# A change to a kernel

A Trainium2 kernel in raw Bass. Each change is traced through the code before it is run; then its result is given, and at the end why.

## The inputs

From the reference program:

~~~python
D_MODEL = 1024
BATCH = 1
SEQ = 512
DEPTH = 1
N_ATTN_HEADS = 8
HEAD_DIM = 64
ATTN_WIDTH = N_ATTN_HEADS * HEAD_DIM
POOL_WIDTH = D_MODEL - ATTN_WIDTH
POOL_WINDOWS = (2, 4, 8, 16)
N_POOL_GROUPS = len(POOL_WINDOWS)
POOL_GROUP = POOL_WIDTH // N_POOL_GROUPS
IN_WIDTH = 3 * ATTN_WIDTH + POOL_WIDTH
MOBA_BLOCK = 256
MOBA_TOPK = 3
QUERY_CHUNK = 32
D_FF = 4 * D_MODEL
EPS = 1e-6
N_MEM = 256
R_HEAD = 64
R_HEADS = D_MODEL // R_HEAD
R_WIDTH = R_HEADS * R_HEAD
R_LORA_W = 64
R_LORA_A = 64
R_LORA_G = 160
LNX_EPS = 64e-5
N_HEADS = 16
N_KV = 4
N_HG = N_HEADS // N_KV
CMP_BLOCK = 32
CMP_STRIDE = 16
CMP_HIDDEN = 256
SEL_BLOCK = 64
SEL_TOPK = 16
WINDOW = 512
Q_BLOCK = 32
FORCE_SCORE = 1e4
REL_BUCKETS = 32
REL_MAX_DIST = 128
CA_HEADS = 4
CA_HEAD_DIM = D_MODEL // CA_HEADS
D_FF_2 = 2816
CONV_W = 3
NORM_EPS = 1e-6
QK_EPS = 1e-6
RWKV_COLS = 3 * R_WIDTH + R_LORA_W + R_LORA_A + R_LORA_G
NSA_KV = N_KV * HEAD_DIM
GATE_COLS = 2 * D_MODEL
_drawn_inputs = setup_inputs
def setup_inputs(seed=0):
    out = dict(first_inputs(seed))
    for name, value in second_inputs(seed + 1).items():
        if name != "x":
            out[name + "_2"] = value
    return out
def setup_inputs(seed=0):
    import zlib
    import numpy as np
    out = dict(_drawn_inputs(seed))
    spreads = {}
    factors = {'norm_mix': 3.377,
     'pool_scale': 4.211,
     'norm_mlp': 2.721,
     'rel_bias_2': 195.312,
     'norm_mix_2': 4.297,
     'rwkv_w2_2': 4.836,
     'rwkv_a0_2': 4.141,
     'rwkv_kk_2': 44.296,
     'rwkv_ka_2': 5.61,
     'rwkv_lnx_w_2': 64.0,
     'rwkv_lnx_b_2': 64.0,
     'nsa_q_gain_2': 26.073,
     'nsa_k_gain_2': 26.021,
     'cmp_pe_k_2': 8.0,
     'cmp_pe_v_2': 26.664,
     'norm_cross_2': 8.0,
     'norm_mem_2': 8.0,
     'ca_q_gain_2': 8.0,
     'ca_k_gain_2': 8.0,
     'norm_ffn_2': 28.702,
     'ffn_conv_b_2': 38.498}
    for name, (base, spread) in spreads.items():
        noise = np.random.default_rng([zlib.crc32(name.encode()), seed]).standard_normal(out[name].shape)
        drawn = base * np.exp(spread * noise) if base else spread * noise
        out[name] = __import__('jax').numpy.asarray(drawn.astype(out[name].dtype))
    for name, factor in factors.items():
        out[name] = (out[name] * factor).astype(out[name].dtype)
    return out
~~~

## The kernel

This version passes the check below. Parts that the changes do not touch are left out, as marked.

~~~python
from contextlib import ExitStack
import concourse.bass as bass
import numpy as np
from concourse import mybir
F32 = mybir.dt.float32
F32R = mybir.dt.float32r
ACT = mybir.ActivationFunctionType
ALU = mybir.AluOpType
AX = mybir.AxisListType
P = 128
S = 512
D = 1024
DT_ = D // P
# ... lines 14 to 21 left out
NKV = 4
# ... lines 23 to 44 left out
def constants():
# ... lines 46 to 49 left out
    parts = {
# ... lines 51 to 53 left out
        "head_mean": (p // HD == c // HD) / HD,
# ... lines 55 to 81 left out
VECS = {}
def vec_columns():
    at = 0
    for name, n in (("norm_mix", 8), ("norm_mlp", 8), ("norm_final", 8), ("pool_scale", 4), ("norm_mix_2", 8),
                    ("mu", 27), ("w0", 8), ("a0", 8), ("k_k", 8), ("k_a", 8), ("r_k", 8), ("lnx_w", 8), ("lnx_b", 8),
                    ("norm_cross", 8), ("norm_mem", 8), ("norm_ffn", 8), ("conv", 3 * FT2), ("conv_b", FT2),
                    ("ca_q_gain", 2), ("ca_k_gain", 2), ("q_gain", 1), ("k_gain", 3), ("pe_k", 32), ("pe_v", 32)):
# ... lines 89 to 92 left out
class Core:
# ... lines 94 to 146 left out
        self.xn_ready = sem("xn_ready")
# ... lines 148 to 171 left out
    def wait_acc_full(self, eng, t):
        eng.wait_ge(self.acc_full, t + 1)
# ... lines 174 to 207 left out
    def split_product(self, pe, out, units, src, wait=False, m=P):
# ... lines 209 to 225 left out
    def vec(self, name, i=0, lo=0, hi=P):
        c = VECS[name] + i
        return self.vecs[lo:hi, c:c + 1]
# ... lines 229 to 270 left out
class Norm(Stage):
    def __init__(self, k, src, dst, gain, wait_src, n=S, source=None, apart=False):
# ... lines 273 to 281 left out
        self.ready0 = k.reserve("xn", DT_)
    def wait_dst(self, pe, j):
        pe.wait_ge(self.k.xn_ready, self.ready0 + j + 1)
# ... lines 285 to 324 left out
    def vector(self, dve):
# ... lines 326 to 329 left out
        for j in range(DT_):
            dve.scalar_tensor_tensor(self.dst[:, j, :], self.src[:, j, :], k.vec(self.gain, j), r,
                                     ALU.mult, ALU.mult).then_inc(k.xn_ready, 1)
class DeferredNorm(Stage):
# ... lines 334 to 352 left out
    def high(self, act, j):
        self.wait_src(act, j)
        act.activation(self.hi[:, j, :], self.x[:, j, :], ACT.Copy, scale=self.k.vec(self.gain, j)).then_inc(
# ... lines 356 to 361 left out
    def tile_vector(self, dve, j):
        self.wait_hi(dve, j)
        dve.scalar_tensor_tensor(self.lo[:, j, :], self.x[:, j, :], self.k.vec(self.gain, j), self.hi[:, j, :].bitcast(F32),
# ... lines 365 to 408 left out
class Normalized(Stage):
    def __init__(self, k, src, dst, gain, root, beside):
        super().__init__(k)
        self.src, self.dst, self.gain, self.root = src, dst, gain, root
        beside.norm = self
        self.ready0 = k.reserve("xn", DT_)
    def wait_dst(self, eng, j):
        eng.wait_ge(self.k.xn_ready, self.ready0 + j + 1)
    def tile_scalar(self, act, j):
        pass
    def tile_vector(self, dve, j):
        dve.scalar_tensor_tensor(self.dst[:, j, :], self.src[:, j, :], self.k.vec(self.gain, j), self.root,
# ... lines 421 to 423 left out
class TwinNorm(Stage):
# ... lines 425 to 440 left out
    def tile_scalar(self, act, j):
# ... lines 442 to 446 left out
        for b in range(2):
            if j >= 2:
                act.wait_ge(k.square_used, self.used0 + 2 * (j - 2) + b + 1)
            act.activation(k.square[:, b if j else 2 + b, :], self.x[:, j, :], ACT.Square,
                           scale=k.vec(self.gain, j) if b else 1.0).then_inc(k.square_ready, 1)
# ... lines 452 to 496 left out
class NormBeside(Stage):
    def __init__(self, k, host, src, dst, gain, wait_src, n):
        super().__init__(k)
        host.beside = self
# ... lines 501 to 505 left out
        self.ready0 = k.reserve("xn", DT_)
    def wait_dst(self, eng, j):
        eng.wait_ge(self.k.xn_ready, self.ready0 + j + 1)
# ... lines 509 to 539 left out
    def vector_step(self, dve, i):
# ... lines 541 to 550 left out
        for j in range(DT_) if i == 5 else ():
            dve.scalar_tensor_tensor(self.dst[:, j, :], self.src[:, j, :], k.vec(self.gain, j), r, ALU.mult,
# ... lines 553 to 559 left out
        self.ts, self.us = [], []
# ... lines 561 to 603 left out
class SplitTiles(Stage):
    def __init__(self, k, name, src, hi, lo, wait_src, alone=False, lo_free=None, hosted=False):
# ... lines 606 to 608 left out
        self.tiles = src.shape[1]
# ... lines 610 to 615 left out
    def scalar(self, act):
        for j in range(0 if self.hosted else self.tiles):
# ... lines 618 to 625 left out
    def gpsimd(self, pool):
        if self.lo_free:
            self.lo_free(pool)
        for j in range(0, self.tiles, 1 if self.alone else 2):
            self.rest(pool, j)
    def vector(self, dve):
        if self.lo_free:
            self.lo_free(dve)
        for j in range(1, self.tiles, 2):
# ... lines 635 to 639 left out
        self.ts, self.us = [], []
# ... lines 641 to 684 left out
class SplitProject(SplitStage):
    def __init__(self, k, outs, src, drains, groups=1, wait=True, after=None, deferred=False):
        super().__init__(k, after)
        self.src, self.drains, self.wait, self.norm, self.deferred = src, drains, wait, None, deferred
        self.beside = None
        for _ in range(outs):
            self.take(groups=groups)
    def tensor(self, pe):
        k = self.k
        for i, t in enumerate(self.ts):
# ... lines 695 to 698 left out
            if self.beside is not None:
                self.beside.tensor_step(pe, i)
    def run(self, eng, name, convert):
        self.convert_first(eng, convert)
        for i, t in enumerate(self.ts):
# ... lines 704 to 728 left out
            if self.beside is not None:
                if name == "scalar":
                    self.beside.scalar_step(eng, i)
                else:
                    self.beside.vector_step(eng, i)
# ... lines 734 to 751 left out
        act.activation(dst, k.acc(t), ACT.Copy, scale=gain).then_inc(k.acc_drained[t % NA], 1)
# ... lines 753 to 828 left out
class Pool(Stage):
# ... lines 830 to 832 left out
        self.ts = [k.take_acc() for _ in range(4)]
# ... lines 834 to 865 left out
    def scalar(self, act):
        k = self.k
        act.wait_ge(k.vec_loaded, 16)
        for g, t in enumerate(self.ts):
            k.wait_acc_full(act, t)
            act.activation(self.cat[:, 4 + g, :], k.acc(t), ACT.Copy, scale=k.vec("pool_scale", g)).then_inc(
# ... lines 872 to 1108 left out
        self.ts = [k.take_aux() for _ in range(4)]
# ... lines 1110 to 1160 left out
class ProjectNorm(Stage):
    def __init__(self, k, outs, src, wait_src, raw, dst, gain, mean, span=1, n=S, eps=EPS, beside=None):
# ... lines 1163 to 1165 left out
        self.ts, self.us, self.mt, self.roots, self.beside = [], [], [], [], beside
        self.begin = self.hosted = None
        for i in range(outs + 1):
# ... lines 1169 to 1172 left out
            if i == 0 and beside is not None:
                beside.move_mean()
# ... lines 1175 to 1178 left out
        self.ready0 = k.reserve("xn", outs)
    def wait_dst(self, eng, i):
        eng.wait_ge(self.k.xn_ready, self.ready0 + i + 1)
    def tensor(self, pe):
        k = self.k
        for i in range(self.outs + 1):
# ... lines 1185 to 1193 left out
            if i == 0 and self.beside is not None:
                self.beside.mean(pe)
# ... lines 1196 to 1204 left out
    def scalar(self, act):
        k = self.k
        k.act_tables(act, LN_EXP)
        for i in range(self.outs + 1):
            if i < self.outs:
# ... lines 1210 to 1214 left out
                if i == 0 and self.beside is not None:
                    act.wait_ge(k.square_used, self.beside.used0 + DT_ - 1)
# ... lines 1217 to 1222 left out
            if i == 0 and self.beside is not None:
                self.beside.root.guess(act)
# ... lines 1225 to 1244 left out
        self.ts = [k.take_acc() for _ in range(2)]
# ... lines 1246 to 1286 left out
class SplitProjectNorm(SplitStage):
    def __init__(self, k, outs, src, raw, dst, gain, mean, span=1, after=None, ahead=None, beside=None, filler=None):
        super().__init__(k, after)
        self.outs, self.src, self.raw, self.dst, self.gain, self.mean, self.span = outs, src, raw, dst, gain, mean, span
        self.mt, self.roots, self.ahead, self.beside = [], [], len(ahead.us) if ahead else 0, beside
        self.filler = filler
        for i in range(outs + 1):
            if i < self.ahead:
                self.ts.append(k.take_acc())
                self.us.append([ahead.us[i]])
                k.bind_split(ahead.us[i], self.ts[i])
            elif i < outs:
                self.take()
            if i == self.ahead and beside is not None:
                beside.take_last_weights()
# ... lines 1302 to 1307 left out
        self.ready0 = k.reserve("xn", outs)
    def wait_dst(self, eng, i):
        eng.wait_ge(self.k.xn_ready, self.ready0 + i + 1)
    def tensor(self, pe):
        k = self.k
        for i in range(self.outs + 1):
# ... lines 1314 to 1327 left out
            if self.beside is not None:
                self.beside.tensor_step(pe, i)
    def convert_second(self, eng, convert):
        if not self.ahead:
            self.convert_first(eng, convert)
            self.convert_next(eng, convert, 0)
    def scalar(self, act):
# ... lines 1335 to 1337 left out
        for i in range(self.outs + 1):
# ... lines 1339 to 1353 left out
            if self.beside is not None:
                self.beside.scalar_step(act, i)
    def vector(self, dve):
        k = self.k
        self.convert_second(dve, k.convert_lo)
        for i in range(self.outs + 1):
# ... lines 1360 to 1370 left out
            if self.beside is not None:
                self.beside.vector_step(dve, i)
# ... lines 1373 to 1403 left out
class Blocks(Stage):
    def __init__(self, k, host, src, raw_ready, staged, closed):
        super().__init__(k)
        host.beside = self
# ... lines 1408 to 1438 left out
class Compress(Stage):
# ... lines 1440 to 1490 left out
    def tensor_step(self, pe, i):
# ... lines 1492 to 1520 left out
        if i == 2:
            k.open_aux(pe, self.mt)
            pe.wait_ge(self.scalar_done, 3)
            pe.matmul(k.aux(self.mt)[:, 0:124], k.const("head_mean"), self.key_norm[:, 0, :], start=True,
# ... lines 1525 to 1547 left out
    def vector_step(self, dve, i):
# ... lines 1549 to 1553 left out
        if i == 4:
# ... lines 1555 to 1558 left out
            dve.scalar_tensor_tensor(self.keys, self.keys_raw, k.vec("k_gain", 0), r, ALU.mult, ALU.mult).then_inc(
# ... lines 1560 to 1563 left out
class Spread(Stage):
    def __init__(self, k, src, dst, waits):
        super().__init__(k)
        self.src, self.dst, self.waits = src, dst, waits
        self.done = k.sem("keys_spread")
    def gpsimd(self, pool):
        for b in range(2):
            for g in range(NKV):
                self.waits[b](pool, g // 2)
                e = g % 2
                for half in range(2):
                    pool.dma_start(self.dst[b][half * HD:(half + 1) * HD, g, :],
                                   self.src[b][e * HD:(e + 1) * HD, g // 2, :]).then_inc(self.done, 16)
    def wait_done(self, eng):
        eng.wait_ge(self.done, 16 * 16)
# ... lines 1579 to 1581 left out
        self.g, self.wait = g, wait
# ... lines 1583 to 1585 left out
class Gated(SplitStage):
    def __init__(self, k, y, xn, merged, tanh, wait_merged, after=None):
        super().__init__(k, after)
        self.y, self.xn, self.merged, self.tanh, self.wait_merged = y, xn, merged, tanh, wait_merged
# ... lines 1590 to 1592 left out
    def tensor(self, pe):
        k = self.k
        for i, t in enumerate(self.ts):
            k.open_acc(pe, t)
            k.split_product(pe, k.acc(t), self.us[i], (self.xn, self.y)[i % 2], wait=(i < 2))
# ... lines 1598 to 1620 left out
class RwkvInputs(SplitStage):
    def __init__(self, k, xn, rkv, zwa, zg, aa, bb, end, lora, tmp, stream, normed, after=None):
        super().__init__(k, after)
        self.xn, self.rkv, self.zwa, self.zg, self.aa, self.bb, self.end = xn, rkv, zwa, zg, aa, bb, end
# ... lines 1625 to 1643 left out
        self.ready0 = k.reserve("xn", 16)
# ... lines 1645 to 1686 left out
    def project(self, pe, i):
# ... lines 1688 to 1690 left out
        k.split_product(pe, k.acc(t)[0:m, :], self.us[n], self.xn, wait=(n == 0), m=m)
# ... lines 1692 to 1699 left out
    def tensor(self, pe):
        k = self.k
        pick, spread = self.tmp["pick"], self.tmp["spread"]
        k.open_aux(pe, self.st)
        for n in range(10):
            self.project(pe, self.order[n])
            if n == 0:
                self.xn.means(pe)
# ... lines 1708 to 1718 left out
        for q in range(8):
# ... lines 1720 to 1723 left out
            pe.matmul(k.aux(self.nt[q]), spread[:, q, :], k.root[0:16, :], start=True, stop=True).then_inc(k.aux_full, 1)
# ... lines 1725 to 1734 left out
    def square(self, act, q):
# ... lines 1736 to 1739 left out
        act.activation(k.square[:, q % 2, :], self.rkv[1][:, q, :], ACT.Square, scale=k.vec("k_k", q)).then_inc(
            k.square_ready, 1)
    def scalar(self, act):
# ... lines 1743 to 1745 left out
        self.xn.guess(act)
# ... lines 1747 to 1794 left out
    def shift(self, dve, i):
# ... lines 1796 to 1800 left out
        dve.tensor_tensor(z, k.acc(t)[0:m, :], self.xn.factor[0:m], ALU.mult).then_inc(self.scaled, 1)
# ... lines 1802 to 1806 left out
        dve.scalar_tensor_tensor(dst[:, 1:S], z[:, 0:S - 1], k.vec("mu", i, 0, m), dst[:, 1:S], ALU.mult,
                                 ALU.add).then_inc(self.shifted, 1)
    def normalize(self, dve, j):
        k = self.k
        x = self.stream
        if j < 8:
            dve.scalar_tensor_tensor(self.normed[:, j, :], x[:, j, :], self.xn.both[:, j:j + 1], self.xn.factor,
                                     ALU.mult, ALU.mult).then_inc(k.xn_ready, 1)
        if j:
            dve.wait_ge(k.xn_ready, self.ready0 + min(2 * j, 15) - (1 if j < 8 else 0))
            dve.scalar_tensor_tensor(x[:, j - 1, :], x[:, j - 1, :], k.vec(self.xn.gain, j - 1), self.xn.inner,
                                     ALU.mult, ALU.mult).then_inc(k.xn_ready, 1)
    def vector(self, dve):
        k, seq, tile = self.k, self.k.after_dve, self.tile
        vec = lambda name, n: k.vecs[:, VECS[name]:VECS[name] + n]
        _, kx, _ = self.rkv
        self.convert_next(dve, k.convert_lo, 0)
        dve.tensor_scalar(self.tmp["mu1"], vec("mu", 27), -1.0, 1.0, ALU.mult, ALU.add)
        dve.tensor_scalar(self.tmp["w0h"], vec("w0", 8), 0.5, None, ALU.mult)
        dve.tensor_scalar(self.tmp["a0h"], vec("a0", 8), 0.5, None, ALU.mult)
        dve.tensor_scalar(self.tmp["kah"], vec("k_a", 8), 0.5, None, ALU.mult)
        dve.tensor_scalar(self.tmp["kac"], vec("k_a", 8), -0.5, 1.0, ALU.mult, ALU.add).then_inc(self.prepared, 1)
        pick, spread = row(self.tmp["pick"]), row(self.tmp["spread"])
        heads = k.const("ident")[0:16, 0:16].unsqueeze(2).to_broadcast([16, 16, HD])
        dve.tensor_copy(spread.rearrange("p (h d) -> p h d", d=HD), heads)
# ... lines 1832 to 1836 left out
        self.xn.take(dve)
        self.convert_next(dve, k.convert_lo, 1)
        self.xn.refine(dve, 0)
        self.convert_next(dve, k.convert_lo, 2)
        for n, i in enumerate(self.order[0:9]):
            self.shift(dve, i)
            if n == 0:
                self.xn.refine(dve, 1)
# ... lines 1845 to 1856 left out
        for q in range(8):
# ... lines 1858 to 1871 left out
            dve.scalar_tensor_tensor(kkn, kx[:, q, :], k.vec("k_k", q), k.aux(self.nt[q]), ALU.mult, ALU.mult).then_inc(
# ... lines 1873 to 2151 left out
class RwkvGated(SplitStage):
    TILES = [("gate", m) for m in range(DT_)] + [("branch", m) for m in range(DT_)]
    EARLY = 5
    def __init__(self, k, scan, zg, zg_ready, y, bonus, var, guess, xn, ys, merged, table, after):
# ... lines 2156 to 2158 left out
        self.xn, self.ys, self.merged, self.table = xn, ys, merged, table
# ... lines 2160 to 2177 left out
    def project(self, pe, i):
        k, (kind, m) = self.k, self.TILES[i]
        k.open_acc(pe, self.ts[i])
        k.split_product(pe, k.acc(self.ts[i]), self.us[i], self.xn if kind == "gate" else self.ys, wait=(m == 0))
# ... lines 2182 to 2191 left out
    def tensor(self, pe):
        k = self.k
        self.scan.wait_y(pe)
        for p in range(9):
            if p < 8:
                k.open_aux(pe, self.mt[p])
                pe.matmul(k.aux(self.mt[p]), k.const("head_mean"), self.y[:, p, :], start=True, stop=True).then_inc(
                    k.aux_full, 1)
            if p:
                k.open_aux(pe, self.vt[p - 1])
                pe.wait_ge(k.square_ready, self.sq0 + p)
                pe.matmul(k.aux(self.vt[p - 1]), k.const("head_mean"), k.square[:, (p - 1) % 4, :], start=True,
# ... lines 2204 to 2210 left out
    def scalar(self, act):
        k = self.k
        self.convert_first(act, k.convert_hi)
        for p in range(8):
# ... lines 2215 to 2218 left out
            self.xn.high(act, p)
# ... lines 2220 to 2237 left out
    def finish(self, dve, p):
        k, y, t = self.k, self.y[:, p, :], self.out[p]
        k.after_dve(dve, dve.scalar_tensor_tensor(y, y, k.vec("lnx_w", p), self.var[:, p, :], ALU.mult, ALU.mult))
        k.after_dve(dve, dve.scalar_tensor_tensor(y, y, k.vec("lnx_b", p), self.bonus[:, p, :], ALU.add, ALU.add))
# ... lines 2242 to 2282 left out
class HostedTiles(SplitTiles):
# ... lines 2284 to 2288 left out
    def scalar_step(self, act, i):
        at = 2 * (i - self.first)
        for j in range(at, at + 2) if 0 <= at < self.tiles else ():
# ... lines 2292 to 2296 left out
        self.ts, self.us = [], []
# ... lines 2298 to 2316 left out
class CrossAttention(Stage):
    BEHIND_TURNS = ((2,), (3,), (4, 5), (6, 7))
    def __init__(self, k, q, keys, values, tiles, out, buf, wait_q, wait_keys):
        super().__init__(k)
        self.q, self.keys, self.values, self.tiles, self.out, self.buf, self.wait_q, self.wait_keys = (
            q, keys, values, tiles, out, buf, wait_q, wait_keys)
# ... lines 2323 to 2325 left out
        tiles.take()
        self.st.append([k.take_aux(), k.take_aux()])
        for h in range(4):
            self.tt.append([k.take_aux(), k.take_aux()])
            for _ in self.BEHIND_TURNS[h]:
                tiles.take()
# ... lines 2332 to 2348 left out
    def tensor(self, pe):
# ... lines 2350 to 2352 left out
        self.tiles.product(pe, 1)
        self.scores(pe, 1)
        for h in range(4):
# ... lines 2356 to 2363 left out
            for i in self.BEHIND_TURNS[h]:
                self.tiles.product(pe, i)
            for c, t in enumerate(self.ot[h]):
                k.open_acc(pe, t)
                self.tiles.wait(pe, 2 * h + c)
# ... lines 2369 to 2419 left out
    def scalar(self, act):
        k, b = self.k, self.buf
        self.exps(act, 0)
        self.tiles.copy(act, 1)
        for h in range(4):
# ... lines 2425 to 2429 left out
            for i in self.BEHIND_TURNS[h]:
                self.tiles.copy(act, i)
# ... lines 2432 to 2435 left out
class ConvFfn(SplitStage):
    def __init__(self, k, xs, hi, lo, abuf, t0, t1, out, after=None):
# ... lines 2438 to 2479 left out
    def vector(self, dve):
# ... lines 2481 to 2483 left out
        for m, t in enumerate(self.bt):
# ... lines 2485 to 2495 left out
            k.after_dve(dve, dve.tensor_scalar(c, a[:, 2:2 + S], k.vec("conv", 2 * FT2 + m), k.vec("conv_b", m),
                                               ALU.mult, ALU.add))
            k.after_dve(dve, dve.scalar_tensor_tensor(c, a[:, 1:1 + S], k.vec("conv", FT2 + m), c, ALU.mult, ALU.add))
            dve.scalar_tensor_tensor(c, a[:, 0:S], k.vec("conv", m), c, ALU.mult, ALU.add).then_inc(self.conv_ready, 1)
# ... lines 2500 to 2552 left out
def build(nc, x, consts, vecs, weights, bucket, rel, rel_last, mem, lora_in, out):
    with ExitStack() as ctx:
# ... lines 2555 to 2567 left out
        gain8 = k.sb("q_gain_scaled", [P, 1])
        with nc.sbuf_tensor("arena", [P, ARENA], F32) as arena:
# ... lines 2570 to 2592 left out
        xn = view(4096, [DT_, S])
# ... lines 2594 to 2596 left out
        def tiles(ap):
            return lambda j: ap[:, j, :]
# ... lines 2599 to 2619 left out
        pv = Project(k, 4, tiles(xn32), nv.wait_dst,
# ... lines 2621 to 2657 left out
                                                           for i in range(8)], after=last))
        pd = down[-1]
        tail = 30272
        both_gains, factor = view(38656, [DT_]), view(35392, [S])
        inner = [view(20480 + S * i, [S]) for i in range(3)]
        twin = TwinNorm(k, "mixer_input", fresh, "norm_final", both_gains, view_r("mixer_input_hi", tail, [DT_, S]),
                        view_r("mixer_input_lo", 0, [DT_, S]), drained(pd), pd, factor, inner)
        twin.both_ready = gain_ready
        lora = view(34368, [1024])
        load_lora = Move(k, "lora_loaded", lora, lora_in, [lambda e: drained(pd)(e, 7)])
        rr, kk, vv, aa, bb = (view(free + 4096 * i, [DT_, S]) for i in range(5))
        zwa, zg, end = view(28672, [S]), view(29184, [2, S]), view(30208, [DT_, NCH])
        spots = [4096 + S * i for i in range(8)] + [35904 + S * i for i in range(5)]
        tmp = {}
        for name, n in (("kkn", 1), ("kka", 1), ("kp", 1), ("p", 2), ("inv", 2), ("a", 1), ("decay", 1),
                        ("mix", 1), ("a", 1)):
            tmp.setdefault(name, []).extend(view(spots.pop(0), [S]) for _ in range(n))
        tmp["spread"], tmp["pick"] = view(spots.pop(0), [8, P], parts=16), view(38528, [8, 16])
        for at, (name, n) in zip((38464, 38472, 38480, 38488, 38496), (("w0h", 8), ("a0h", 8), ("kah", 8), ("kac", 8), ("mu1", 27))):
            tmp[name] = view(at, [n])
        tmp["sum"] = tmp["decay"]
        save_xn = Move(k, "xn_saved", xn_dram, view(24576, [DT_, S]), [lambda e: inp.wait_normed(e)])
        save_x = Move(k, "x_saved", x_dram, fresh, [lambda e: inp.wait_stream(e)])
        inp = RwkvInputs(k, twin, (rr, kk, vv), zwa, zg, aa, bb, end, lora, tmp, fresh, view(24576, [DT_, S]), after=pd)
        inp.tmp_free, inp.normed_saved = save_x.wait_done, save_xn.wait_done
        inp.lora_loaded = load_lora.wait_done
        place = [view(S * i, [DT_, CH]) for i in range(8)] + [view(tail + S * i, [DT_, CH]) for i in range(15)]
        place += [k.square[:, i, :].rearrange("p (a b) -> p a b", b=CH) for i in range(4)]
        names = ("x32", "x32", "x64", "x64", "rbt", "rbt", "d2", "d4", "d2t", "me0", "me1", "ml0", "ml1", "rhs", "half",
                 "akt", "mn", "g", "vn", "bn", "kn", "rkt", "rkk", "d", "dt")
        sbuf = dict(zip(names, place))
        for i, n in enumerate(("x32", "x64", "rbt")):
            sbuf[n] = place[2 * i:2 * i + 2]
        for n, shared in (("d8", "d"), ("d4t", "dt"), ("cross", "mn"), ("sa", "g")):
            sbuf[n] = sbuf[shared]
        sbuf["z"] = view(28672, [DT_, CH])
        sbuf["d2t_me0"] = view(tail, [2, DT_, CH])
        ra = arena[:, 8192:8192 + 2 * 12288].rearrange("p (s n) -> p s n", s=2)
        load_xn = Move(k, "xn_back", xn, xn_dram, [inp.wait_scaled])
        scan = RwkvScan(k, inp, sbuf, ra)
        begin_gated = Begin(k)
        xs6 = SplitTiles(k, "gate_input", xn, view_r("gate_input_hi", 0, [DT_, S]),
                         view_r("gate_input_lo", 24576, [DT_, S]),
                         lambda e, j: (scan.wait_end(e), load_xn.wait_done(e)), alone=True, hosted=True)
        merged = aa
        tanh = view(34944, [2, S])
        tab, hot_in = view(36100, [3, HQ], parts=BUCKETS + 1), view(36200, [1024], parts=BUCKETS + 1)
        hot = view_r("one_hot_sb", 16384, [1024])[0:BUCKETS + 1]
        table_rows = TableRows(k, rel, rel_last, bucket, tab, hot_in, hot, rows,
                               scan.wait_end)
        ys = SplitTiles(k, "rwkv_y", rr, view_r("rwkv_y_hi", 12288, [DT_, S]), view_r("rwkv_y_lo", 30272, [DT_, S]),
                        lambda e, c: br.wait_out(e, c), alone=True, hosted=True)
        br = RwkvGated(k, scan, zg, inp.zg_ready, rr, vv, view(30272, [DT_, S]), kk, xs6, ys, merged, table_rows, begin_gated)
        wide = view(8192, [HQ, S])
        q2 = view(16384, [DT_, S])
        kd = [view(24576 + 2048 * i, [NKV, S]) for i in range(2)]
        vs = [view(28672 + 1024 * i, [NT, 256]) for i in range(2)]
        comp = view(30720, [HQ, NT * NCMP])
        comp_line = view(30720, [HQ * NT * NCMP + 1])
        gate = view(32704, [NT, 48])
        kraw = [view(32896 + 1024 * i, [2, S]) for i in range(2)]
        kc, vc = view(28672, [2, S]), view(29696, [2, S])
        staged = (view(32896, [16, 124]), row(k.square)[:, 0:16 * 124].rearrange("p (a b) -> p a b", b=124))
        chid, keys_raw, key_norm = view(37224, [2, 249]), view(37724, [124]), view(38232, [4, 124])
        craw, ctmp = view(32896, [2, 256], parts=124), view(33408, [2, 256], parts=124)
        keys, values = view(37848, [124]), view(37972, [NKV, HD], parts=64)
        buf2 = Buffers(view, [0, TRI_N, 2 * TRI_N] + [32896 + TRI_N * i for i in range(3)], 36736, 3840)
        tb = BiasTables(k, table_rows, view(36200, [1024], parts=HQ), line_dram, wide_dram, wide, comp,
                        lambda e: k.wait_acc_full(e, br.ts[-1]))
        pkv = SplitProject(k, 4, xs6, [copy_out(k, (kc, vc)[i // 2][:, i % 2, :]) for i in range(4)], wait=False, after=br)
        ahead = Ahead(k)
        blocks = Blocks(k, pkv, (kc, vc), lambda e, b: k.wait_acc_drained(e, pkv.ts[2 * b + 1]), staged,
                        chid[:, 1, 248:249])
        def gate_tanh():
            def scalar(act, t):
                k.wait_acc_full(act, t)
                act.activation(gate, k.acc(t)[:, 0:NT * 48].rearrange("p (b m) -> p b m", m=48), ACT.Tanh,
                               scale=0.5).then_inc(k.acc_drained[t % NA], 1)
            return {"scalar": scalar}
        pg = Project(k, 1, tiles(xn), lambda pe, c: None, [gate_tanh()], kind="tokens", m=48)
# ... lines 2738 to 2750 stand in the diff
        pairs = []
        for pair in range(DT_):
            g = pair // 2
            slot = (g % 2) * 2 + g // 2
            ready = []
            if pair == 0:
                ready = [lambda pe: nq.wait_dst(pe, 7), spread.wait_done, lambda pe: pe.wait_ge(cs.done, 1),
                         lambda pe: [k.wait_acc_drained(pe, t) for p_ in pvs for t in p_.ts]]
            for b in range(2):
                at = 6 * pair + 1 + b
                pairs.append(HeadPair(q2[:, pair, :], kd[b][:, g, :],
                                      lambda j, e, b=b, g=g: vs[b][:, j, g * HD:(g + 1) * HD],
                                      lambda e, pair=pair: wide[:, 2 * pair + e, :], gate=gate[:, :, at:at + 4:3],
                                      compressed=(comp_line[:, 2 * pair * NT * NCMP:], values[:, slot, :]) if b == 0 else None,
                                      first=(b == 0), last=(b == 1), ready=ready if b == 0 else ()))
        begin_gated2 = Begin(k)
        at2 = Attention(k, "nsa", pairs, lambda p: q2[:, p, :], buf2)
        load_x = Move(k, "x_back", k.x, x_dram, [save_x.wait_done, lambda e: at2.wait_out(e, DT_ - 1)])
        mem_t = view(32768, [DT_, N_MEM])
        load_mem = Move(k, "mem_loaded", mem_t, mem, [lambda e: at2.wait_out(e, DT_ - 1)])
        xs7 = SplitTiles(k, "gate2_input", xn, view_r("gate2_input_hi", 8192, [DT_, S]),
                         view_r("gate2_input_lo", 12288, [DT_, S]), lambda e, j: at2.wait_out(e, DT_ - 1))
        ys2 = SplitTiles(k, "nsa_y", q2, view_r("nsa_y_hi", 24576, [DT_, S]), view_r("nsa_y_lo", 28672, [DT_, S]),
                         lambda e, j: at2.wait_out(e, DT_ - 1))
        bn = Gated(k, ys2, xs7, merged, tanh,
                   wait_merged=lambda e: [k.wait_acc_drained(e, t) for t in br.bt], after=begin_gated2)
        ms = SplitTiles(k, "merged", merged, view_r("merged_hi", 16384, [DT_, S]), view_r("merged_lo", 4096, [DT_, S]),
                        lambda e, c: e.wait_ge(k.merged_ready, c + 1))
        def add_half(i):
            def vector(dve, t):
                if i == 0:
                    load_x.wait_done(dve)
                k.wait_acc_full(dve, t)
                dve.scalar_tensor_tensor(k.x[:, i, :], k.acc(t), 0.5, k.x[:, i, :], ALU.mult, ALU.add).then_inc(
                    k.acc_drained[t % NA], 1)
            return {"vector": vector}
        pm = SplitProject(k, 8, ms, [add_half(i) for i in range(8)], after=bn)
        nm = NormBeside(k, pm, mem_t, mem_t, "norm_mem", lambda e, j: load_mem.wait_done(e), N_MEM)
        xn32 = view(8192, [DT_, S])
        nx = Norm(k, k.x, xn32, "norm_cross", drained(pm), source=pm, apart=True)
        q3, k3 = view(12288, [DT_, S]), view(16384, [DT_, N_MEM])
        v3, o3 = view(18432, [2, D]), view(24576, [DT_, S])
        pk = ProjectNorm(k, 8, tiles(mem_t), nm.wait_dst, tiles(k3), tiles(k3),
                         lambda i: k.vec("ca_k_gain", i % 2), "ones256", span=2, n=N_MEM, beside=nx)
        xs8 = HostedTiles(k, pk, "cross_input", xn32, view_r("cross_input_hi", 28672, [DT_, S]),
                          view_r("cross_input_lo", 20480, [DT_, S]), nx.wait_dst)
        begin_cross = Begin(k, pk, inside=True)
        mv = MemoryValues(k, mem_t, v3)
        pq3 = SplitProjectNorm(k, 8, xs8, tiles(q3), tiles(q3), lambda i: k.vec("ca_q_gain", i % 2), "ones256", span=2,
                               after=begin_cross, filler=mv)
        buf3 = CrossBuffers(view, 28672)
        ca = CrossAttention(k, q3, k3, v3, mv, o3, buf3, pq3.wait_dst, lambda pe: pk.wait_dst(pe, 7))
        begin_out3 = Begin(k, ca, inside=True)
        os3 = SplitTiles(k, "cross_out", o3, view_r("cross_out_hi", 20480, [DT_, S]),
                         view_r("cross_out_lo", 32768, [DT_, S]), ca.wait_out)
        pco = SplitProject(k, 8, os3, [add_residual(k, k.x[:, i, :]) for i in range(8)], after=begin_out3)
        xs5 = DeferredNorm(k, "ffn_input", k.x, "norm_ffn", view_r("ffn_input_hi", 4096, [DT_, S]),
                           view_r("ffn_input_lo", 8192, [DT_, S]), drained(pco), source=pco)
        ff = ConvFfn(k, xs5, view_r("ffn_hi", 12288, [FT2, S]), view_r("ffn_lo", 23552, [FT2, S]), view(34816, [2, 2 + S]),
                     view(36868, [2, S]), view(35844, [2, S]), k.square[:, 0:2], after=pco)
        pf = SplitProject(k, 8, ff, [add_scaled(k, k.x[:, i, :], k.root[:, :], (k.root_y, k.root_in)[i % 2][:, :]) for i in range(8)],
                          groups=(8, 8, 6), after=ff)
        Store(k, out, drained(pf))
        def scaled_gain(dve):
            dve.tensor_scalar(gain8[:, :], k.vec("q_gain"), 0.125, None, ALU.mult).then_inc(gain_ready, 1)
            first, second = (k.vecs[:, VECS[n]:VECS[n] + DT_] for n in ("norm_final", "norm_mix_2"))
            dve.tensor_tensor(both_gains, first, second, ALU.mult).then_inc(gain_ready, 1)
            dve.wait_ge(gain_ready, 2)
        stages = k.stages
        block = ctx.enter_context(nc.Block())
        @block.sync
        def _(sp):
            for s in stages:
                s.sync(sp)
        @block.tensor
        def _(pe):
            for s in stages:
                s.tensor(pe)
        @block.vector
        def _(dve):
# ... lines 2831 to 2897 left out
def vectors(a):
# ... lines 2899 to 2904 left out
    parts = {
# ... lines 2906 to 2911 left out
        "k_gain": twice(a["nsa_k_gain_2"][0]), "pe_k": twice(a["cmp_pe_k_2"][0]), "pe_v": twice(a["cmp_pe_v_2"][0]),
# ... lines 2913 to 2939 left out
~~~

## The check

Each version is built for the chip and then run in the instruction-level simulator with its race detector on. The run must end, and the outputs must be finite and agree with the reference within bounds. A version can fail by a data race, a semaphore race, a deadlock, NaN or inf, wrong values, a read of memory that it has not written, or a refusal by the build. The simulator fills memory that was never written with NaN and refuses most reads of bytes that still belong to an earlier tile. The race detector takes semaphore waits and drains, with what follows from them, as order. Queue order serves between TensorE's matmuls and transposes, except in the row-tile case below; on another engine it does not order a compute instruction's write after an earlier compute instruction's read, whatever the distance. It also counts as data races, when nothing orders them, two engines on one PSUM bank and 32-partition quadrant, reads included; two matmuls from different row tiles of one tiling mode into one bank and quadrant; and two Pool instructions in which different Q7 cores both read or both write the same 16 partitions, the cores being counted from each operand's start partition. A wait on an engine's compute instruction covers its earlier compute instructions. Most reads of SBUF or PSUM bytes last written under another tensor's name are refused, padding included.

## Change 1, to the kernel above

~~~diff
--- before.py
+++ after.py
@@ -2738,13 +2738,14 @@
         Gates(k, gate, lambda e: k.wait_acc_drained(e, pg.ts[0]))
         cmp_ = Compress(k, blocks, craw, ctmp, chid, keys_raw, key_norm, keys, values)
         tb.close, tb.wait_hidden = blocks.close, cmp_.wait_hidden
-        nq = SplitProjectNorm(k, 8, xs6, tiles(q2), tiles(q2), lambda i: gain8[:, 0:1], "head_mean", ahead=ahead, beside=cmp_)
-        nk = ProjectNorm(k, 4, tiles(xn), lambda pe, c: None, lambda i: kraw[i // 2][:, i % 2, :],
-                         lambda i: kraw[i // 2][:, i % 2, :], lambda i: k.vec("k_gain", 1 + i // 2), "head_mean")
+        nq = SplitProjectNorm(k, DT_ + 4, xs6, lambda i: q2[:, i, :] if i < DT_ else kraw[(i - DT_) // 2][:, i % 2, :],
+                              lambda i: q2[:, i, :] if i < DT_ else kraw[(i - DT_) // 2][:, i % 2, :],
+                              lambda i: gain8[:, 0:1] if i < DT_ else k.vec("k_gain", 1 + (i - DT_) // 2), "head_mean",
+                              ahead=ahead, beside=cmp_)
         cmx = view(36060, [2, HQ * NT])
         cs = CompressedSoftmax(k, q2, keys, comp, gate, cmx, nq.wait_dst,
                                cmp_.wait_done, tb.wait_ready)
-        spread = Spread(k, kraw, kd, [lambda e, g, b=b: nk.wait_dst(e, 2 * b + g) for b in range(2)])
+        spread = Spread(k, kraw, kd, [lambda e, g, b=b: (k.wait_acc_full(e, nq.ts[-1]), nq.wait_dst(e, DT_ + 2 * b + g)) for b in range(2)])
         pvs = [Project(k, 2, tiles(xn), lambda pe, c: None,
                        [copy_tokens(k, vs[b][:, :, i * P:(i + 1) * P], P) for i in range(2)], kind="tokens")
                for b in range(2)]
~~~

### Trace

1. Hunk, first part: `nq` grows from 8 to `DT_ + 4` = 12 outputs; raw and destination are `q2` for i<8 and `kraw` for i=8..11, and the gain is `gain8` or `k_gain` columns 1 and 2. `nk`, a `ProjectNorm` reading `xn`, is removed. It touches acc/aux tickets, the weight stream, `xn_ready`, `xs6` hi/lo and the `Compress` steps. Second part: the `Spread` wait becomes `wait_acc_full(e, nq.ts[-1])` plus `nq.wait_dst(e, DT_ + 2*b + g)`.

2. Indices. i=8: (0)//2=0, 0%2=0, giving `kraw[0][:,0,:]`; i=9: `kraw[0][:,1,:]`; i=10: `kraw[1][:,0,:]`; i=11: `kraw[1][:,1,:]`. Gains are `1 + (i-8)//2` = 1,1,2,2, as in `nk`. `k_gain` has 3 columns, so 2 is inside. The mean is `head_mean` with span 1, unchanged. Every output keeps the gain that it had.

3. `xn_ready` counting. `nq` reserves 12 where 8+4 were reserved, so later `ready0` values do not move. `Spread` calls `self.waits[b](pool, g // 2)`: b=0 gives 8,8,9,9 and b=1 gives 10,10,11,11, and each DMA reads `kraw[b]` tile g//2. The attention wait `nq.wait_dst(pe, 7)` still names the last query tile.

4. Longer life of the split input. `xs6` lo is 24576..28672; `kd` is `view(24576 + 2048*i, [4, 512])`, exactly the same words. Formerly only products 0..7 read lo, and the key products read `xn`. Can a spread DMA for tile 8 overwrite lo while products 9..11 still read it? The tile-8 norm alone would not prevent that. The new `wait_acc_full(e, nq.ts[-1])` does: `ts` receives one ticket per output, the last for i=11, and `wait_acc_full` waits for `t + 1`. Matmuls complete in program order (the Trainium skill's TensorE page), so all reads of lo are finished before any DMA starts.

5. `xs6` hi is 0..4096, and `buf2` begins at 0. Its attention writers act on scores, which PE issues after all `nq` products. PE order therefore covers reads by products 8..11. The `Attention` body is left out; the printed stage order supports this.

6. Life of `kraw`, 32896..34944. `kraw[0]` tile 0 is 32896..33408, which is `craw`; tile 1 is 33408..33920, which is `ctmp`; `staged[0]` runs to 34880. Formerly these bytes were overwritten after `nq` with all Compress steps. Now the raw copy of output 8 comes inside the host. Do the Compress readers finish first? At i=2 PE already does the mean of `key_norm`, and at i=4 DVE writes `keys` from `keys_raw`, both outside 32896..34944. The MLP hidden data precede `keys_raw`. Staged reads by PE precede product 8, whose acc_full ACT must await. The steps for values are left out; the visible schedule puts the key chain several products ahead.

7. Names: all buffers here are views of one `arena`, so changed use between `craw` and `kraw` is not a change of tensor name, and each `kraw` tile is written whole before the norm and DMA read it.

8. Extra besides. `tensor_step`, `scalar_step` and `vector_step` now run for i=0..12 instead of 0..8. The visible bodies use equality tests (`i == 2`, `i == 4`), so trips 9..12 select none of those. Other branches are left out.

9. Weights. Outputs 0..7 were taken by `nq`, then four by `nk`; the constructor still takes twelve in that order. `ahead` supplies the first few, and `take_last_weights` remains at `i == self.ahead`. The split form converts on ACT and DVE; the takes for 8..11 go through `self.take()`. Whether both kinds share a DRAM layout is in omitted lines. Split hi/lo products have accuracy meant for the query path, so the key values should stay close.

10. Deadlock. Pool waits for product 11 and its norm. Nothing in `nq` shown waits for `keys_spread`; only attention's `ready` does. `cs` needs `nq.wait_dst` and the Compress result, both earlier. No cycle appears. PSUM tickets still come from the same counters, with one fewer mean-pipeline drain.

11. Weighing. The certain-looking hazard, `kd` over `xs6` lo, is closed by `k.wait_acc_full(e, nq.ts[-1])`. The riskiest remaining access is the raw copy to `kraw` over `craw` at i=8, guarded by acc_full of product 8 behind the Compress PE steps, with some steps unseen. The forecast is a pass, with a data race as the residual risk.

Verdict before the run: it passes the check (chance of passing: 75 in 100).

### Result

The version passed the check.

## Why change 1 passed

A near version failed with a data race:

~~~text
RaceCondition: Single-core race (core 0)
WRITE(arena) without proper synchronization with prior op READ(gate_input_lo) which is PE instruction #7126, but this WRITE is only synchronized with PE instructions through #7084. The current op is SDMA packets on SWDGE queue 0 (qPoolDynamic) engines 0,1,2,3,4,5,6,7,8,9,10,11,12,13,14,15 (#10 on engine 0).
Prior Instruction I-8910 :  PE Matmult out=[dt.float32@ps_set:[[4096, 128], [1, 512]]] in=[dt.float32r@gate_input_lo_set:[[4096, 128], [1, 512]], dt.float32r@w_hi_set:[[2048, 128], [1, 128]]] start_tensor_calc=False stop_tensor_calc=False tile_size=(128, 128) tile_position=(0, 0) 
[cut]
~~~

From that version to this one:

~~~diff
--- before.py
+++ after.py
@@ -2746,5 +2746,5 @@
         cs = CompressedSoftmax(k, q2, keys, comp, gate, cmx, nq.wait_dst,
                                cmp_.wait_done, tb.wait_ready)
-        spread = Spread(k, kraw, kd, [lambda e, g, b=b: nq.wait_dst(e, DT_ + 2 * b + g) for b in range(2)])
+        spread = Spread(k, kraw, kd, [lambda e, g, b=b: (k.wait_acc_full(e, nq.ts[-1]), nq.wait_dst(e, DT_ + 2 * b + g)) for b in range(2)])
         pvs = [Project(k, 2, tiles(xn), lambda pe, c: None,
                        [copy_tokens(k, vs[b][:, :, i * P:(i + 1) * P], P) for i in range(2)], kind="tokens")
~~~

Adding the four key products to `nq` makes PE read `gate_input_lo` at words 24576 to 28672 through output 11. `kd` is `view(24576 + 2048 * i, [NKV, S])` for i = 0, 1, the same words. Waiting for norm 8 does not order a spread DMA behind the last products, which still read those words. How far it does reach depends on where `tensor` issues the mean of output 8, in lines left out.

`k.wait_acc_full(e, nq.ts[-1])`, placed before `nq.wait_dst(...)`, closes this. The Pool queue holds each spread DMA until the accumulator of output 11 is full. The check's rule that a wait on an engine's compute instruction covers its earlier compute instructions then covers every earlier PE read. The Trainium skill's TensorE page agrees that matmuls complete in program order.

The near version lacked only that wait. Its message names a DMA write to `arena` on qPoolDynamic, ordered with PE only through #7084, against the read of `gate_input_lo` by PE #7126. That the write goes to `kd` is likely: the message as printed here, which is cut, does not show its address, but `Spread` issues Pool DMAs into `kd` and the cure lies in its wait.

In the kernel before the change, `nk` projected the keys from `xn`, and waiting on a norm of `nk` put the DMAs behind all of `nq`'s earlier products.

The trace in hindsight. The forecast was right. Step 4 decided it: it found the exact overlap of `kd` and `xs6` lo, 24576 to 28672, and the added wait that closes it. The near run confirms that the norm wait alone falls short.

Step 7 is false in "all buffers here are views of one `arena`": the split halves are made by `view_r` under their own names, and the message prints `gate_input_lo` beside `arena`.

Steps 5, 6, 8 and 9 rested partly on left-out lines: the attention body, the value steps of `Compress`, its other branches and the weight layout. The pass settles these doubts for the simulator's check only; a chip run was not run.

To carry over. When further products are added to a stage that reads a shared input, find what is later written over that input and check that the writer waits for the last product, and not only for the norm of the tile it copies.
